# A change to a kernel

A Trainium2 kernel in raw Bass. Each change is traced through the code before it is run; then its result is given, and at the end why.

## The inputs

From the reference program:

~~~python
D_MODEL = 1024
BATCH = 1
SEQ = 256
DEPTH = 2
D_A = 512
CONV_WIDTH = 3
H_B = 4
DK_B = 128
DV_B = 128
D_BK = H_B * DK_B
D_BV = H_B * DV_B
HGRN_CHUNK = 16
G_C = 4
GC_CH = 128
D_C = G_C * GC_CH
SGU_CHUNK = 128
D_FF = 2816
N_EXPERTS = 8
TOP_K = 2
D_FF_EXPERT = 2816
N_DENSE = (DEPTH + 1) // 2
N_MOE = DEPTH // 2
N_IN = 3 * D_A + 2 * D_BK + 2 * D_BV + 2 * D_C + 3 * D_MODEL
EPS = 1e-6
LB_FLOOR = 1e-30
kernel_name = "hybrid_conv_hgrn2_gmlp_moe_adaln"
_drawn_inputs = setup_inputs
def setup_inputs(seed: int = 0) -> dict:
    key = jax.random.key(seed)
    ks = jax.random.split(key, 32)
    f32 = jnp.float32
    def nrm(k, shape, scale):
        return jax.random.normal(k, shape, f32) * scale
    return {
        "x": nrm(ks[0], (BATCH, SEQ, D_MODEL), 1.0),
        "c": nrm(ks[1], (BATCH, D_MODEL), 1.0),
        "ada_w": nrm(ks[2], (DEPTH, D_MODEL, 6 * D_MODEL), D_MODEL ** -0.5),
        "ada_b": nrm(ks[3], (DEPTH, 6 * D_MODEL), 0.02),
        "norm_mix_w": 1.0 + nrm(ks[4], (DEPTH, D_MODEL), 0.02),
        "norm_ffn_w": 1.0 + nrm(ks[5], (DEPTH, D_MODEL), 0.02),
        "w_in": nrm(ks[6], (DEPTH, D_MODEL, N_IN), D_MODEL ** -0.5),
        "conv_w": nrm(ks[7], (DEPTH, CONV_WIDTH, D_A), CONV_WIDTH ** -0.5),
        "hgrn_lb_logits": nrm(ks[8], (DEPTH, D_BK), 0.5),
        "hgrn_norm_w": 1.0 + nrm(ks[9], (DEPTH, D_BV), 0.02),
        "sgu_norm_w": 1.0 + nrm(ks[10], (DEPTH, D_C), 0.02),
        "sgu_w": nrm(ks[11], (DEPTH, G_C, SGU_CHUNK, SGU_CHUNK), SGU_CHUNK ** -0.5),
        "sgu_b": 1.0 + nrm(ks[12], (DEPTH, G_C, SGU_CHUNK), 0.1),
        "w_br_a": nrm(ks[13], (DEPTH, D_A, D_MODEL), D_A ** -0.5),
        "w_br_b": nrm(ks[14], (DEPTH, D_BV, D_MODEL), D_BV ** -0.5),
        "w_br_c": nrm(ks[15], (DEPTH, D_C, D_MODEL), D_C ** -0.5),
        "w_o": nrm(ks[16], (DEPTH, D_MODEL, D_MODEL), D_MODEL ** -0.5),
        "ffn_w1": nrm(ks[17], (N_DENSE, D_MODEL, D_FF), D_MODEL ** -0.5),
        "ffn_w3": nrm(ks[18], (N_DENSE, D_MODEL, D_FF), D_MODEL ** -0.5),
        "ffn_w2": nrm(ks[19], (N_DENSE, D_FF, D_MODEL), D_FF ** -0.5),
        "moe_router_w": nrm(ks[20], (N_MOE, D_MODEL, N_EXPERTS), D_MODEL ** -0.5),
        "moe_router_b": nrm(ks[21], (N_MOE, N_EXPERTS), 0.01),
        "moe_w1": nrm(ks[22], (N_MOE, N_EXPERTS, D_MODEL, D_FF_EXPERT), D_MODEL ** -0.5),
        "moe_w3": nrm(ks[23], (N_MOE, N_EXPERTS, D_MODEL, D_FF_EXPERT), D_MODEL ** -0.5),
        "moe_w2": nrm(ks[24], (N_MOE, N_EXPERTS, D_FF_EXPERT, D_MODEL), D_FF_EXPERT ** -0.5),
        "final_norm_w": 1.0 + nrm(ks[25], (D_MODEL,), 0.02),
    }
def setup_inputs(seed=0):
    import zlib
    import numpy as np
    out = dict(_drawn_inputs(seed))
    spreads = {}
    factors = {'hgrn_lb_logits': 3.821,
     'hgrn_norm_w': 14.009,
     'sgu_norm_w': 17.71,
     'moe_router_b': 33.455,
     'final_norm_w': 7.944,
     'norm_ffn_w': 3.29}
    for name, (base, spread) in spreads.items():
        noise = np.random.default_rng([zlib.crc32(name.encode()), seed]).standard_normal(out[name].shape)
        drawn = base * np.exp(spread * noise) if base else spread * noise
        out[name] = __import__('jax').numpy.asarray(drawn.astype(out[name].dtype))
    for name, factor in factors.items():
        out[name] = (out[name] * factor).astype(out[name].dtype)
    return out
~~~

## The kernel

This version passes the check below. Parts that the changes do not touch are left out, as marked.

~~~python
from contextlib import ExitStack
import concourse.bass as bass
# ... lines 3 to 8 stand in the diff
ALU = mybir.AluOpType
ACT = mybir.ActivationFunctionType
AX_X = mybir.AxisListType.X
T = 256
TT = T // P
D = 1024
KD = D // P
HB = 4
FF = 2816
NF = FF // P
NE = 8
# ... lines 20 to 23 left out
RING = 11
PANEL = 2048
NLEV = 9
CAP = 104
JEX = -(-T // CAP) - 1
REX = (2 * T) // (CAP + 1)
MAXI = NE + REX
COLS = {n: 512 * c for c, n in enumerate(["ab", "ac", "ah", "q", "f", "i", "g", "u", "v"])}
GATE0 = {"a": 4608, "b": 5632, "c": 6656}
HEAD_GROUPS = ["f", "q", "ab", "ac", "ah", "i", "v", "u", "g"]
BRANCHES = ["a", "c", "b"]
ADA_B, C_ROW, LB_ROW, NA_ROWS = 0, 96, 104, 112
# ... lines 36 to 42 stand in the diff
        for g in HEAD_GROUPS:
            plan += [((l, g, j), "A" if g in ("f", "ab", "ac", "i", "u") else "D") for j in range(2)]
        for b in BRANCHES:
            plan += [((l, "gate" + b, j), "A") for j in range(4)]
            plan += [((l, "y" + b, j), "D") for j in range(4)]
        plan += [((l, "wo", j), "D") for j in range(4)]
        if l == 0:
# ... lines 50 to 56 stand in the diff
    for l in range(DEPTH):
        plan += [((l, "norm1"), "A")] + [((l, "lev", j), "D") for j in range(NLEV)]
        plan += [((l, "sgu"), "D"), ((l, "o"), "D"), ((l, "ostat"), "A")]
        if l == 0:
            plan += [(("ada", s), "D") for s in (2, 3, 4)]
        plan += [((l, "norm2"), "A")]
# ... lines 63 to 69 stand in the diff
    down = 0
    for l in range(DEPTH):
        for g in HEAD_GROUPS:
            plan += [("unit", UNIT_AT[(l, g, 1)] + 1)] * 2
# ... lines 74 to 83 left out
UNITS = unit_plan()
EVENTS = event_plan()
UNIT_AT = {k: n for n, (k, _) in enumerate(UNITS)}
EVENT_AT = {k: n for n, (k, _) in enumerate(EVENTS)}
PANELS = panel_plan()
def emptied(plan, upto, who):
    return sum(1 for _, w in plan[:upto + 1] if w == who)
def program(nc, x, c, ada_w, ada_b, norm_mix_w, norm_ffn_w, w_in, conv_w, lb_logits, hgrn_norm_w,
# ... lines 92 to 94 left out
    with ExitStack() as ctx:
        def sb(name, shape, dt=F32):
            return ctx.enter_context(nc.sbuf_tensor(name, shape, dt))
        def sem(name):
# ... lines 99 to 110 stand in the diff
        masks = sb("masks", [P, NLEV - 1, P], U8)
        wT = sb("wT", [P, DEPTH, HB, P])
        sgub = sb("sgub", [P, DEPTH, HB, P])
        vecs = sb("vecs", [P, NA_ROWS + NB_ROWS])
# ... lines 115 to 118 left out
        ident = sb("ident", [P, P])
# ... lines 120 to 133 left out
        nitem = sb("nitem", [P, 1], I32)
# ... lines 135 to 137 left out
        FB, KB, QB, GB, QT, KT, ITOK, AB, AC, AH = (work[:, j, :] for j in range(10))
        VTOK, UB, GS, YB, OSQ, OSD = AB, AC, KB, FB, KT, QT
        hidden0 = work[:, 0:6, :].rearrange("p a b -> p (a b)")[:, 0:NF * T].rearrange("p (f t) -> p f t", t=T)
        xrow = sig[:, :, :].rearrange("p a b -> p (a b)").rearrange("p (t d) -> p t d", t=TT)
        stackA = merged[:, 0, 0:P]
        stackB = merged[:, 1, 0:P]
        wrow = merged[:, 2:6, :].rearrange("p a b -> p (a b)").rearrange("p (l g s) -> p l g s", l=DEPTH, g=HB)
        htok = work[:, 0:2, :]
# ... lines 146 to 153 stand in the diff
        g2bc = adacc[:, 0, :]
        fwbc = adacc[:, 1, :]
        s_small = sem("small_loaded")
        s_x = sem("x_loaded")
        s_panel = [sem(f"panel{i}_loaded") for i in range(RING)]
        s_adap = [sem(f"adapanel{i}_loaded") for i in range(2)]
        s_fw = sem("finalw_loaded")
        s_out = sem("out_stored")
        s_down = sem("down_panel_used")
# ... lines 163 to 166 left out
        s_unit = sem("unit_ready")
        s_uA = sem("act_unit_emptied")
        s_uD = sem("dve_unit_emptied")
        s_ev = sem("event_ready")
        s_eA = sem("act_event_emptied")
        s_eD = sem("dve_event_emptied")
# ... lines 173 to 178 left out
        s_h = sem("h_chunk_ready")
        s_a = sem("act_step")
        s_v = sem("dve_step")
        s_sig = sem("sigmoid_ready")
# ... lines 183 to 189 left out
        s_gw = sem("gate_rows_ready")
        s_items = sem("items_ready")
        s_prob = sem("top2_prob_ready")
        s_zero = sem("expert_buffers_zeroed")
# ... lines 194 to 199 stand in the diff
        def khalf(w, half, col):
            return w[half * 512:(half + 1) * 512, col:col + GROUP].rearrange("(k p) n -> p k n", p=P)
        def rows2(w, j):
            return w[j * 256:(j + 1) * 256, :].rearrange("(k p) n -> p k n", p=P)
        def mixer_sources(l):
            src = []
# ... lines 206 to 214 left out
        def ffn_sources(w1, w3, w2):
            src = []
            for g in range(FF // GROUP):
                src += [(4, khalf(w, h, g * GROUP)) for w in (w1, w3) for h in range(2)]
            rest = FF // GROUP * GROUP
            src += [(8, w[:, rest:FF].rearrange("(k p) n -> p k n", p=P)) for w in (w1, w3)]
            return src + [(2, rows2(w2, j)) for j in range(NF // 2)]
        N_SMALL = 12
        @block.sync
        def _(sp):
            def load(pos, k, src):
                sp.dma_start(panel(pos).rearrange("p (k n) -> p k n", k=k), src).then_inc(s_panel[pos % RING], 16)
            xr = x[0].rearrange("(t p) d -> p t d", p=P)
            sp.dma_start(xrow, xr).then_inc(s_x, 16)
# ... lines 229 to 234 left out
            for n, (k, src) in enumerate(srcs):
                pos = ADA_PANELS + n
                if pos >= RING:
                    what, count = PANELS[pos - RING]
# ... lines 239 to 276 stand in the diff
        @block.gpsimd
        def _(pool):
            step = 0
            def link(ins):
                nonlocal step
                step += 1
                ins.then_inc(s_pool, 1)
                pool.wait_ge(s_pool, step)
# ... lines 285 to 288 left out
            pool.iota(iotas[:, 0, :], pattern=[[0, P]], base=0, channel_multiplier=1).then_inc(s_const, 1)
            pool.iota(iotas[:, 1, :], pattern=[[1, P]], base=0, channel_multiplier=0).then_inc(s_const, 1)
# ... lines 291 to 302 left out
            for j in range(40):
# ... lines 304 to 309 left out
                if j == 20:
                    pool.wait_ge(s_ev, EVENT_AT[(0, "o")] + 1)
                    pool.memset(sc[:, :, :, :], 0.0).then_inc(s_sc, 1)
            pool.wait_ge(s_ev, EVENT_AT[("ada", 11)] + 1)
            pool.dma_start(fwbc, final_norm_w.rearrange("(a d) -> a d", a=1).to_broadcast([P, D])).then_inc(s_fw, 16)
            pool.wait_ge(s_uD, emptied(UNITS, UNIT_AT[(1, "wo", 3)], "D"))
# ... lines 316 to 321 stand in the diff
            def open_unit(key):
                n = units[0]
                assert UNITS[n][0] == key, (key, UNITS[n])
                if n >= 4:
                    who = UNITS[n - 4][1]
                    pe.wait_ge(s_uA if who == "A" else s_uD, emptied(UNITS, n - 4, who))
                units[0] += 1
                return psU[n % 4]
            def open_event(key):
                n = events[0]
                assert EVENTS[n][0] == key, (key, EVENTS[n])
                if n >= 2:
                    who = EVENTS[n - 2][1]
                    pe.wait_ge(s_eA if who == "A" else s_eD, emptied(EVENTS, n - 2, who))
                events[0] += 1
                return psA[2 * (n % 2)], psA[2 * (n % 2) + 1]
# ... lines 338 to 341 left out
            def arrived(pos):
                pe.wait_ge(s_panel[pos % RING], 16 * (pos // RING + 1))
            def mm(o, a, b, start, stop):
                return pe.matmul(o, a, b, start=start, stop=stop, skip_group_check=True)
# ... lines 346 to 388 left out
            def level(l, j):
# ... lines 390 to 393 left out
                banks = open_event((l, "lev", j))
# ... lines 395 to 401 left out
            def sgu_mix(l):
                pe.wait_ge(s_uD, emptied(UNITS, UNIT_AT[(l, "v", 1)], "D"))
                banks = open_event((l, "sgu"))
# ... lines 405 to 410 left out
            def attend(l):
                pe.wait_ge(s_eD, emptied(EVENTS, EVENT_AT[(l, "lev", NLEV - 1)], "D"))
                pe.wait_ge(s_uA, emptied(UNITS, UNIT_AT[(l, "i", 1)], "A"))
                banks = open_event((l, "o"))
# ... lines 415 to 422 left out
            def head_stat(l):
                pe.wait_ge(s_osq, l + 1)
                banks = open_event((l, "ostat"))
# ... lines 426 to 428 left out
            def mixer(l):
# ... lines 430 to 447 left out
                for b in BRANCHES:
# ... lines 449 to 453 left out
                    src = {"a": AH, "c": UB, "b": YB}[b]
                    pe.wait_ge(s_y, 3 * l + {"a": 1, "c": 2, "b": 3}[b])
                    for j in range(4):
# ... lines 457 to 466 left out
                        last.then_inc(s_unit, 1)
# ... lines 468 to 472 left out
                for gg in range(2):
                    for _ in project(lambda j: (l, "wo", 2 * gg + j), merged, chunk_m if gg == 0 else None):
                        pass
# ... lines 476 to 504 stand in the diff
                sums = {-(-8 * (n + 1) // 3) + 1: 5 + n for n in range(7)}
# ... lines 506 to 513 stand in the diff
                        four = list(banks)
                    else:
                        four += list(banks)
                for j in range(NF // 2):
                    pos = base + 2 * RING + j
                    arrived(pos)
                    for kk in range(2):
                        f = 2 * j + kk
                        pe.wait_ge(s_uD, emptied(UNITS, UNIT_AT[("ffn", f)], "D"))
                        w = panel(pos).rearrange("p (k n) -> p k n", k=2)
                        for m in range(KD):
                            last = mm(four[m // 2][:, (m % 2) * T:(m % 2 + 1) * T], w[:, kk, m * P:(m + 1) * P],
                                      hidden0[:, f, :], f == 0 and m % 2 == 0, f == NF - 1)
                            if f == NF - 1 and m == 3:
                                last.then_inc(s_ev, 1)
                    last.then_inc(s_down if j < NF // 2 - 1 else s_ev, 1)
            pe.wait_ge(s_const, 2)
            pe.wait_ge(s_x, 16)
            for j in range(4):
# ... lines 533 to 537 left out
                last.then_inc(s_unit, 1)
# ... lines 539 to 541 left out
            pe.transpose(bank[:, NA_ROWS:NA_ROWS + NB_ROWS], stackB[0:NB_ROWS, :],
                         ident[0:NB_ROWS, 0:NB_ROWS]).then_inc(s_unit, 1)
            for l in range(DEPTH):
                bank = open_unit(("wt", l))
                for g in range(HB):
                    last = pe.transpose(bank[:, g * P:(g + 1) * P], wrow[:, l, g, :], ident[:, :])
                last.then_inc(s_unit, 1)
# ... lines 549 to 554 stand in the diff
                    if tt == 0:
                        pe.wait_ge(s_h, 3 * KD + k + 1)
                    last = mm(bank[:, tt * NE:(tt + 1) * NE], hT[:, k, tt * P:(tt + 1) * P], rtw[:, k, :],
                              k == 0, k == KD - 1)
            last.then_inc(s_unit, 1)
# ... lines 560 to 565 left out
            mm(bank[:, 2 * NE:3 * NE], ones[:, :], route[:, 0, NE:2 * NE], False, True).then_inc(s_unit, 1)
            for key, src in (("htok", hT), ("xtok", xT)):
                for j in range(4):
                    bank = open_unit((key, j))
                    tt, half = j // 2, j % 2
# ... lines 571 to 573 left out
                    last.then_inc(s_unit, 1)
            pe.wait_ge(s_gw, 1)
            for j in range(2):
                bank = open_unit(("g2", j))
                for m in range(4):
                    last = mm(bank[:, m * P:(m + 1) * P], merged[:, 4 * j + m, 0:P], ident[:, :], True, True)
                last.then_inc(s_unit, 1)
            def gather(banks):
                for m in range(KD):
# ... lines 583 to 647 stand in the diff
            def link(ins):
                step[0] += 1
                ins.then_inc(s_a, 1)
                act.wait_ge(s_a, step[0])
            def unit(key):
                n = UNIT_AT[key]
                act.wait_ge(s_unit, n + 1)
                return psU[n % 4]
            def event(key):
                n = EVENT_AT[key]
                act.wait_ge(s_ev, n + 1)
                return psA[2 * (n % 2)], psA[2 * (n % 2) + 1]
            def copy(o, i):
                return act.activation(o, i, ACT.Copy)
# ... lines 662 to 677 left out
            for dst, src in small_loads:
                act.dma_start(dst, src).then_inc(s_small, 16)
            for j in range(4):
                copy(xT[:, 2 * j:2 * j + 2, :].rearrange("p a b -> p (a b)"), unit(("x", j))[:, :]).then_inc(s_uA, 1)
            copy(vecs[:, :], unit(("vec", 0))[:, 0:NA_ROWS + NB_ROWS]).then_inc(s_uA, 1)
            act.wait_ge(s_uA, 5)
            act.activation(cact[:, :], vecs[:, C_ROW:C_ROW + KD], ACT.Sigmoid).then_inc(s_cact, 1)
# ... lines 685 to 705 left out
            def half(buf, j):
                return buf[:, j * 512:(j + 1) * 512]
            def mixer(l):
                norm(l, 0)
                for g in HEAD_GROUPS:
                    for j in range(2):
# ... lines 712 to 722 left out
                        else:
                            if g == "u" and j == 0:
                                act.wait_ge(s_y, 3 * l + 1)
                            copy(half({"ab": AB, "ac": AC, "i": ITOK, "u": UB}[g], j), bank[:, :]).then_inc(s_uA, 1)
                        if (g, j) == ("g", 0):
                            banks = event((l, "o"))
                            act.activation(half(OSQ, 0), banks[0][:, :], ACT.Square)
                            act.activation(half(OSQ, 1), banks[1][:, :], ACT.Square).then_inc(s_osq, 1)
                for n, b in enumerate(BRANCHES):
                    for j in range(4):
                        bank = unit((l, "gate" + b, j))
                        if n == 0:
                            act.wait_ge(s_uD, emptied(UNITS, UNIT_AT[(l, "g", 1)], "D"))
                        elif n == 1:
                            act.wait_ge(s_uD, emptied(UNITS, UNIT_AT[(l, "ya", j)], "D"))
                        else:
                            act.wait_ge(s_mg, 8 * l + j + 1)
                        act.activation(sig[:, j, :], bank[:, :], ACT.Sigmoid).then_inc(s_uA, 1)
                        if n == 0 and j == 0:
                            banks = event((l, "ostat"))
                            std(half(OSD, 0), banks[0][:, :], P)
                            std(half(OSD, 1), banks[1][:, :], P).then_inc(s_eA, 1)
                norm(l, 1)
            mixer(0)
            for f in range(NF):
                bank = unit(("ffn", f))
                act.activation(sig[:, f % 4, 0:T], bank[:, 0:T], ACT.Sigmoid).then_inc(s_sig, 1)
# ... lines 750 to 752 left out
            act.activation(cur[:, 4:6], cur[:, 0:2], ACT.Sigmoid, scale=-1.0).then_inc(s_prob, 1)
            for key, dst in (("htok", htok), ("xtok", xtok)):
                for j in range(4):
                    copy(dst[:, j // 2, (j % 2) * 512:(j % 2 + 1) * 512], unit((key, j))[:, :]).then_inc(s_uA, 1)
            for j in range(2):
# ... lines 758 to 775 stand in the diff
                step[0] += 1
                act.wait_ge(s_a, step[0])
                std(vst[:, 2 + tt:3 + tt], vst[:, tt:tt + 1], D).then_inc(s_vst, 1)
        @block.vector
        def _(dve):
            step = [0]
            def link(ins):
                step[0] += 1
                ins.then_inc(s_v, 1)
            def settle():
                dve.wait_ge(s_v, step[0])
            def unit(key):
                n = UNIT_AT[key]
                dve.wait_ge(s_unit, n + 1)
                return psU[n % 4]
            def unit_done(key):
                dve.wait_ge(s_uD, emptied(UNITS, UNIT_AT[key], "D"))
            def event(key):
                n = EVENT_AT[key]
                dve.wait_ge(s_ev, n + 1)
                return psA[2 * (n % 2)], psA[2 * (n % 2) + 1]
            TTN, TS, STT = dve.tensor_tensor, dve.tensor_scalar, dve.scalar_tensor_tensor
# ... lines 798 to 831 left out
            def product(s, k):
                n = 4 * s + k // 2
                if s < 2:
                    src, ready, turn = ring[:, n, :], s_panel[n], 1
                else:
                    m = n - ADA_PANELS
                    src, ready, turn = adar[:, m % 2, :], s_adap[m % 2], m // 2 + 1
                src = src[:, (k % 2) * D:(k % 2 + 1) * D]
# ... lines 840 to 856 left out
            def modulate(s):
                l, part = s // 6, s % 6
# ... lines 859 to 872 left out
            def half(buf, j):
                return buf[:, j * 512:(j + 1) * 512]
            def prepare(l, j):
                h = 2 ** (j - 1)
                F, G, q, k, qt, kt = (b.rearrange("p (n c h) -> p n c h", c=2, h=h) for b in (FB, GB, QB, KB, QT, KT))
# ... lines 878 to 895 left out
            def keep_scores(l, j):
                banks = event((l, "lev", j))
# ... lines 898 to 913 left out
            def mixer(l):
# ... lines 915 to 982 left out
                banks = event((l, "sgu"))
# ... lines 984 to 999 left out
                banks = event((l, "o"))
# ... lines 1001 to 1044 left out
            turn = {-(-8 * (n + 1) // 3) + 2: 5 + n for n in range(7)}
# ... lines 1046 to 1059 left out
            for e in range(2):
                banks = event(f"down{e}")
# ... lines 1062 to 1073 left out
            def pair(row):
# ... lines 1075 to 1114 left out
            src, shift = 2, 1
            while shift < NO:
# ... lines 1117 to 1120 left out
                src, shift = dst, 2 * shift
# ... lines 1122 to 1134 left out
            dve.tensor_copy(itemi[:, :], items[:, :, 0]).then_inc(s_items, 1)
# ... lines 1136 to 1157 left out
                        link(ins)
                ins.then_inc(s_sel, 1)
            for ch in range(KD):
                ins = TS(merged[:, ch, 0:P], ones[:, :], mod[:, 1, 40 + ch:41 + ch], None, ALU.mult)
# ... lines 1162 to 1176 stand in the diff
                    n_link[0] += 1
                    ins.then_inc(s_v, 1)
# ... lines 1179 to 1217 stand in the diff
                TTN(oacc[:, tt, :], oacc[:, tt, :], g2bc, ALU.mult).then_inc(s_gw, 1)
            for tt in range(TT):
                dve.wait_ge(s_gw, 2 + tt)
                TTN(oacc[:, tt, :], oacc[:, tt, :], xtok[:, tt, :], ALU.add).then_inc(s_fst, 1)
# ... lines 1222 to 1245 left out
~~~

## The check

Each version is built for the chip and then run in the instruction-level simulator with its race detector on. The run must end, and the outputs must be finite and agree with the reference within bounds. A version can fail by a data race, a semaphore race, a deadlock, NaN or inf, wrong values, a read of memory that it has not written, or a refusal by the build. The simulator fills memory that was never written with NaN and refuses most reads of bytes that still belong to an earlier tile.

## Change 1, to the kernel above

~~~diff
--- before.py
+++ after.py
@@ -3,6 +3,7 @@
 from concourse import mybir
 P = 128
 F32 = mybir.dt.float32
+F32R = mybir.dt.float32r
 I32 = mybir.dt.int32
 U32 = mybir.dt.uint32
 U8 = mybir.dt.uint8
@@ -36,7 +37,22 @@
 NMIX, NFFN, CONV, HNW, SNW, NB_ROWS = 0, 16, 32, 56, 64, 72
 ADA_PANELS = 8
 DOWN0 = NF // 2 - 1
-EXP_UNITS = NF + 5
+PIECE = 1024
+GROUPS = [list(range(4 * g, min(4 * g + 4, NF))) for g in range(-(-NF // 4))]
+HID_PIECES = [8 if len(g) == 4 else 4 for g in GROUPS]
+HID = sum(HID_PIECES)
+NPC = HID + NF
+RAW = 11
+SPL = 6
+AHEAD = SPL - 1
+USED0 = SPL
+assert NPC % RAW == 0 and NPC % SPL == 0 and NPC % 3 == 0
+G_END = [sum(HID_PIECES[:g + 1]) for g in range(len(GROUPS))]
+G_W1 = [G_END[g] - HID_PIECES[g] // 2 for g in range(len(GROUPS))]
+GATHER_AT = HID + 8
+def low_part(n):
+    return ("G", n // 3 + 1) if n % 3 == 2 else ("V", n - n // 3 + (1 if n % 3 < 2 else 0))
+LOWS = {"V": 2 * NPC // 3, "G": NPC // 3}
 def unit_plan():
     plan = [(("x", j), "A") for j in range(4)] + [(("vec", 0), "A"), (("wt", 0), "D"), (("wt", 1), "D")]
     for l in range(DEPTH):
@@ -50,7 +66,7 @@
             plan += [(("ffn", j), "D") for j in range(NF)]
     plan += [("logits", "D"), ("rank", "D")]
     plan += [(("htok", j), "A") for j in range(4)] + [(("xtok", j), "A") for j in range(4)]
-    plan += [(("g2", j), "A") for j in range(2)] + [("sel0", "D")]
+    plan += [(("g2", j), "A") for j in range(2)] + [("sel0", "gates")]
     return plan
 def event_plan():
     plan = [(("ada", 0), "D"), (("ada", 1), "D")]
@@ -63,7 +79,7 @@
         if l == 0:
             plan += [(("ada", s), "D") for s in range(5, 12)]
             plan += [("down0", "D"), ("down1", "D")]
-    plan += [("gather0", "A")]
+    plan += [("gather0", "tokens")]
     return plan
 def panel_plan():
     plan = [("ada", j + 1) for j in range(ADA_PANELS)]
@@ -99,12 +115,18 @@
             return ctx.enter_context(nc.semaphore(name))
         psU = [ctx.enter_context(nc.psum_tensor(f"psU{i}", [P, 512], F32)) for i in range(4)]
         psA = [ctx.enter_context(nc.psum_tensor(f"psA{i}", [P, 512], F32)) for i in range(4)]
-        ring = sb("ring", [P, RING, PANEL])
-        adar = sb("adar", [P, 2, PANEL])
+        T_BANKS = [psA[2 * (EVENT_AT["gather0"] % 2) + j] for j in range(2)]
+        Y_BANKS = [psA[2 * ((EVENT_AT["gather0"] + 1) % 2) + j] for j in range(2)]
+        with ExitStack() as dense:
+            ring, adar, hT, merged = (dense.enter_context(nc.sbuf_tensor(n, shape, F32)) for n, shape in (
+                ("ring", [P, RING, PANEL]), ("adar", [P, 2, PANEL]), ("hT", [P, KD, T]), ("merged", [P, KD, T])))
+        moe = [("raw", [P, RAW, PIECE], F32), ("split", [P, SPL, 2, PIECE], F32R),
+               ("hidE", [P, 2, NF, CAP], F32R), ("xE", [P, 2, KD, CAP], F32R)]
+        raw, split, hidE, xE = (sb(*m) for m in moe)
+        pad = (RING + 4) * PANEL - RAW * PIECE - 2 * SPL * PIECE - 2 * (NF + KD) * CAP
+        sb("pad", [P, pad])
         adacc = sb("adacc", [P, 2, D])
         xT = sb("xT", [P, KD, T])
-        hT = sb("hT", [P, KD, T])
-        merged = sb("merged", [P, KD, T])
         sig = sb("sig", [P, 4, 512])
         work = sb("work", [P, 10, 1024])
         sc = sb("sc", [P, 3, HB, P])
@@ -146,8 +168,6 @@
         xtok = work[:, 2:4, :]
         oacc = work[:, 4:6, :]
         ye = work[:, 6, :]
-        hidE = work[:, 7:10, :].rearrange("p a b -> p (a b)")[:, 0:NF * CAP].rearrange("p (f s) -> p f s", s=CAP)
-        xE = merged[:, :, :].rearrange("p a b -> p (a b)")[:, 0:KD * CAP].rearrange("p (k s) -> p k s", s=CAP)
         scf = sc[:, :, :, :].rearrange("p a b c -> p (a b c)")
         gwT = scf[:, 0:2 * T].rearrange("p (a t) -> p a t", t=T)
         sel = scf[:, 2 * T:2 * T + 4 * CAP].rearrange("p (a t s) -> p a t s", a=2, t=TT)
@@ -194,6 +214,22 @@
         s_rt = sem("routing_ready")
         s_fin = sem("final_rows_ready")
         s_fst = sem("final_stat_ready")
+        s_raw = [sem(f"piece{i}_loaded") for i in range(RAW)]
+        s_hi = sem("act_high_parts")
+        s_lo = {"V": sem("dve_low_parts"), "G": sem("pool_low_parts")}
+        s_used = sem("pieces_used")
+        s_silu = sem("hidden_sigmoid_rows")
+        s_hrow = sem("hidden_rows_ready")
+        s_turn = sem("hidden_rows_turned")
+        s_hhi = sem("hidden_high_ready")
+        s_hlo = sem("hidden_low_ready")
+        s_gath = sem("tokens_gathered")
+        s_xhi = sem("tokens_high_ready")
+        s_xlo = sem("tokens_low_ready")
+        s_sct = sem("scatter_results")
+        s_add = sem("scatter_added")
+        s_gate = sem("gate_columns_ready")
+        s_ye = sem("expert_rows_ready")
         block = ctx.enter_context(nc.Block())
         def panel(pos):
             return ring[:, pos % RING, :]
@@ -239,38 +275,44 @@
                     sp.wait_ge(used[what], count)
                 load(pos, k, src)
             def item_sources(e):
-                return ffn_sources(moe_w1[0, bass.ds(e, 1)].rearrange("a d f -> (a d) f"),
-                                   moe_w3[0, bass.ds(e, 1)].rearrange("a d f -> (a d) f"),
-                                   moe_w2[0, bass.ds(e, 1)].rearrange("a f d -> (a f) d"))
-            def first_panels(i, e):
-                for n, (k, src) in enumerate(item_sources(e)[:RING]):
+                w1, w3 = (w[0, bass.ds(e, 1)].rearrange("a d f -> (a d) f") for w in (moe_w1, moe_w3))
+                w2 = moe_w2[0, bass.ds(e, 1)].rearrange("a f d -> (a f) d")
+                src = []
+                for g, tiles in enumerate(GROUPS):
+                    k = PIECE // (P * len(tiles))
+                    cols = slice(tiles[0] * P, (tiles[-1] + 1) * P)
+                    src += [(k, w[q * k * P:(q + 1) * k * P, cols].rearrange("(k p) n -> p k n", p=P))
+                            for w in (w1, w3) for q in range(KD // k)]
+                return src + [(1, w2[f * P:(f + 1) * P, :].rearrange("(k p) n -> p k n", p=P)) for f in range(NF)]
+            def load_piece(n, k, src):
+                sp.dma_start(raw[:, n % RAW, :].rearrange("p (k n) -> p k n", k=k), src).then_inc(s_raw[n % RAW], 16)
+            def first_pieces(i, e):
+                for n, (k, src) in enumerate(item_sources(e)[:RAW]):
                     sp.lower_ap(src)
-                    if n < RING - 1:
-                        sp.wait_ge(s_down, (i - 1) * (RING - 1) + (DOWN0 + n + 1))
-                    else:
-                        sp.wait_ge(s_ev, (i - 1) * 2 + (len(EVENTS) + 2))
-                    load(n, k, src)
-            def other_panels(i, e):
-                for n, (k, src) in enumerate(item_sources(e)[RING:]):
+                    who, count = low_part(NPC - RAW + n)
+                    sp.wait_ge(s_lo[who], (i - 1) * LOWS[who] + count)
+                    load_piece(n, k, src)
+            def other_pieces(i, e):
+                for n, (k, src) in list(enumerate(item_sources(e)))[RAW:]:
                     sp.lower_ap(src)
-                    unit = min(4 * (n // 4) + 4, NF)
-                    sp.wait_ge(s_unit, i * EXP_UNITS + (len(UNITS) + unit))
-                    load(n, k, src)
-            for n, (k, src) in enumerate(item_sources(0)[:RING]):
-                what, count = PANELS[len(PANELS) - RING + n]
+                    who, count = low_part(n - RAW)
+                    sp.wait_ge(s_lo[who], i * LOWS[who] + count)
+                    load_piece(n, k, src)
+            for n, (k, src) in enumerate(item_sources(0)[:RAW]):
+                what, count = PANELS[len(PANELS) - RING + n * PIECE // PANEL]
                 sp.wait_ge(used[what], count)
-                load(n, k, src)
+                load_piece(n, k, src)
             with sp.Fori(0, NE - 1) as e:
-                other_panels(e, e)
-                first_panels(e + 1, e + 1)
-            other_panels(NE - 1, NE - 1)
+                other_pieces(e, e)
+                first_pieces(e + 1, e + 1)
+            other_pieces(NE - 1, NE - 1)
             sp.wait_ge(s_items, 1)
             n_items = sp.value_load(nitem[0:1, 0:1], min_val=NE, max_val=MAXI)
             with sp.If(n_items > NE):
                 with sp.Fori(NE, n_items) as i:
                     e = sp.value_load(itemi[0:1, bass.ds(i, 1)], min_val=0, max_val=NE - 1)
-                    first_panels(i, e)
-                    other_panels(i, e)
+                    first_pieces(i, e)
+                    other_pieces(i, e)
             sp.wait_ge(s_fin, 2)
             sp.dma_start(out[0].rearrange("(t p) d -> p t d", p=P), oacc).then_inc(s_out, 16)
             sp.wait_ge(s_out, 16)
@@ -316,6 +358,14 @@
             pool.memset(oacc, 0.0).then_inc(s_zero, 1)
             pool.memset(ye, 0.0).then_inc(s_zero, 1)
             pool.memset(gwT[:, 0, :], 0.0).then_inc(s_zero, 1)
+            pool.wait_ge(s_items, 1)
+            n_items = pool.value_load(nitem[0:1, 0:1], min_val=NE, max_val=MAXI)
+            with pool.Fori(0, n_items) as i:
+                for n in range(NPC):
+                    if low_part(n)[0] == "G":
+                        pool.wait_ge(s_hi, i * NPC + (n + 1))
+                        pool.tensor_tensor(split[:, n % SPL, 1, :], raw[:, n % RAW, :],
+                                           split[:, n % SPL, 0, :].bitcast(F32), ALU.subtract).then_inc(s_lo["G"], 1)
         @block.tensor
         def _(pe):
             units, events, panels = [0], [0], [ADA_PANELS]
@@ -476,29 +526,28 @@
                 if l == 0:
                     ada_sum(4)
                 norm_stat((l, "norm2"), 2 * l + 2)
-            def hidden(key, rhs, width, arrive, panel_at, first_wait, after=None, open_=None):
+            def hidden(base, after):
                 for f in range(NF):
                     g, m = f // 4, f % 4
                     full = g < FF // GROUP
-                    bank = open_(f)
+                    bank = open_unit(("ffn", f))
                     for which in range(2):
                         for k in range(KD):
                             if full:
-                                n = 4 * g + 2 * which + k // 4
-                                w = panel_at(n).rearrange("p (k n) -> p k n", k=4)[:, k % 4, m * P:(m + 1) * P]
+                                n = base + 4 * g + 2 * which + k // 4
+                                w = panel(n).rearrange("p (k n) -> p k n", k=4)[:, k % 4, m * P:(m + 1) * P]
                                 fresh = m == 0 and k % 4 == 0
                             else:
-                                n = 4 * g + which
-                                w = panel_at(n).rearrange("p (k n) -> p k n", k=8)[:, k, m * P:(m + 1) * P]
+                                n = base + 4 * g + which
+                                w = panel(n).rearrange("p (k n) -> p k n", k=8)[:, k, m * P:(m + 1) * P]
                                 fresh = m == 0 and k == 0
                             if fresh:
-                                arrive(n)
+                                arrived(n)
                             if f == 0 and which == 0:
-                                first_wait(k)
-                            last = mm(bank[:, which * T:which * T + width], w, rhs[:, k, :], k == 0, k == KD - 1)
+                                pe.wait_ge(s_h, KD + k + 1)
+                            last = mm(bank[:, which * T:(which + 1) * T], w, hT[:, k, :], k == 0, k == KD - 1)
                     last.then_inc(s_unit, 1)
-                    if after:
-                        after(f)
+                    after(f)
             def dense_ffn():
                 base = panels[0]
                 take_panels(3 * RING)
@@ -506,8 +555,7 @@
                 def after(f):
                     if f in sums:
                         ada_sum(sums[f])
-                hidden("ffn", hT, T, lambda n: arrived(base + n), lambda n: panel(base + n),
-                       lambda k: pe.wait_ge(s_h, KD + k + 1), after, lambda f: open_unit(("ffn", f)))
+                hidden(base, after)
                 for key in ("down0", "down1"):
                     banks = open_event(key)
                     if key == "down0":
@@ -549,6 +597,11 @@
             mixer(0)
             dense_ffn()
             mixer(1)
+            pe.wait_ge(s_zero, 3)
+            pe.wait_ge(s_eA, emptied(EVENTS, EVENT_AT[(1, "norm2")], "A"))
+            for half in range(2):
+                last = mm(Y_BANKS[half][0:CAP, :], gwT[:, 0, 0:CAP], ye[:, half * 512:(half + 1) * 512], True, True)
+            last.then_inc(s_used, USED0)
             bank = open_unit("logits")
             for tt in range(TT):
                 for k in range(KD):
@@ -583,65 +636,83 @@
                     for tt in range(TT):
                         last = mm(banks[m // 4][:, (m % 4) * CAP:(m % 4 + 1) * CAP], htok[:, tt, m * P:(m + 1) * P],
                                   sel[:, 0, tt, :], tt == 0, tt == 1)
-                last.then_inc(s_ev, 1)
+                return last
             def turn_gates(bank):
                 for tt in range(TT):
                     last = pe.transpose(bank[0:CAP, tt * P:(tt + 1) * P], sel[:, 1, tt, :], ident[:, :])
-                last.then_inc(s_unit, 1)
+                return last
+            def scatter(j):
+                tt, half = j // 2, j % 2
+                mm(psU[j][:, :], gwT[0:CAP, 0, tt * P:(tt + 1) * P], ye[0:CAP, half * 512:(half + 1) * 512],
+                   True, True).then_inc(s_sct, 1)
             pe.wait_ge(s_sel, 1)
             pe.wait_ge(s_uA, emptied(UNITS, UNIT_AT[("htok", 3)], "A"))
-            turn_gates(open_unit("sel0"))
-            gather(open_event("gather0"))
+            turn_gates(open_unit("sel0")).then_inc(s_unit, 1)
+            gather(open_event("gather0")).then_inc(s_ev, 1)
             assert units[0] == len(UNITS) and events[0] == len(EVENTS) and panels[0] == len(PANELS)
-            U0, E0 = len(UNITS), len(EVENTS)
-            uD0, eA0, eD0 = (emptied(UNITS, U0, "D"), emptied(EVENTS, E0, "A"), emptied(EVENTS, E0, "D"))
-            base = len(PANELS)
-            def scatter(i):
-                for j in range(4):
-                    tt, half = j // 2, j % 2
-                    n = NF + j
-                    bank = psU[(U0 + n) % 4]
-                    pe.wait_ge(s_uD, i * EXP_UNITS + (uD0 + n - 3))
-                    mm(bank[:, :], gwT[0:CAP, 0, tt * P:(tt + 1) * P], ye[0:CAP, half * 512:(half + 1) * 512],
-                       True, True).then_inc(s_unit, 1)
-            pe.wait_ge(s_uA, emptied(UNITS, U0, "A"))
-            pe.wait_ge(s_zero, 3)
+            pe.wait_ge(s_uA, emptied(UNITS, len(UNITS), "A"))
             pe.wait_ge(s_items, 1)
             n_items = pe.value_load(nitem[0:1, 0:1], min_val=NE, max_val=MAXI)
             with pe.Fori(0, n_items) as i:
-                def item_arrived(n):
-                    pe.wait_ge(s_panel[n % RING], i * 48 + 16 * ((base + n) // RING + 1))
-                def item_unit(f):
-                    pe.wait_ge(s_uD, i * EXP_UNITS + (uD0 + (f - 3 if f > 3 else 0)))
-                    return psU[(U0 + f) % 4]
-                def tokens_in(k):
-                    if k == 0:
-                        pe.wait_ge(s_eA, i + eA0)
-                hidden("item", xE, CAP, item_arrived, lambda n: panel(n), tokens_in, None, item_unit)
-                scatter(i)
+                def piece(n, stationary, outs):
+                    who, count = low_part(n)
+                    pe.wait_ge(s_lo[who], i * LOWS[who] + count)
+                    for xs, ws in ((0, 0), (0, 1), (1, 0)):
+                        for o, k, cols, first, end in outs:
+                            last = mm(o, stationary(xs, k), split[:, n % SPL, ws, cols],
+                                      first and xs == 0 and ws == 0, end and xs == 1)
+                    last.then_inc(s_used, 1)
+                def turn(g):
+                    pe.wait_ge(s_hrow, i * len(GROUPS) + (g + 1))
+                    if g >= 2:
+                        pe.wait_ge(s_hlo, i * len(GROUPS) + (g - 1))
+                    for m in range(len(GROUPS[g])):
+                        last = pe.transpose(T_BANKS[g % 2][:, m * CAP:(m + 1) * CAP],
+                                            sig[0:CAP, 2 + g % 2, m * P:(m + 1) * P], ident[0:CAP, 0:CAP])
+                    last.then_inc(s_turn, 1)
+                n = 0
+                for g, tiles in enumerate(GROUPS):
+                    width = len(tiles) * P
+                    if g == 0:
+                        pe.wait_ge(s_xlo, i + 1)
+                    elif g == 1:
+                        pe.wait_ge(s_gate, i + 1)
+                    else:
+                        pe.wait_ge(s_hrow, i * len(GROUPS) + (g - 1))
+                    for which in range(2):
+                        o = psU[2 * (g % 2) + which][0:CAP, 0:width]
+                        per = PIECE // width
+                        for q in range(KD // per):
+                            piece(n, lambda xs, k: xE[:, xs, k, :],
+                                  [(o, q * per + kk, slice(kk * width, (kk + 1) * width),
+                                    q == 0 and kk == 0, q == KD // per - 1 and kk == per - 1) for kk in range(per)])
+                            n += 1
+                    if g:
+                        turn(g - 1)
+                pe.wait_ge(s_ye, i + 1)
+                for j in range(2):
+                    scatter(j)
+                turn(len(GROUPS) - 1)
+                for j in range(2, 4):
+                    scatter(j)
                 pe.wait_ge(s_sel, i + 2)
-                pe.wait_ge(s_uD, i * EXP_UNITS + (uD0 + NF + 1))
-                turn_gates(psU[(U0 + NF + 4) % 4])
-                pe.wait_ge(s_eA, i + eA0)
-                gather((psA[2 * (E0 % 2)], psA[2 * (E0 % 2) + 1]))
-                pair = (psA[2 * ((E0 + 1) % 2)], psA[2 * ((E0 + 1) % 2) + 1])
-                pe.wait_ge(s_eD, i + eD0)
-                for j in range(NF // 2):
-                    item_arrived(2 * RING + j)
-                    for kk in range(2):
-                        f = 2 * j + kk
-                        pe.wait_ge(s_uD, i * EXP_UNITS + (uD0 + f + 1))
-                        w = panel(2 * RING + j).rearrange("p (k n) -> p k n", k=2)
-                        for half in range(2):
-                            last = mm(pair[half][0:CAP, :], hidE[:, f, :], w[:, kk, half * 512:(half + 1) * 512],
-                                      f == 0, f == NF - 1)
-                    last.then_inc(s_down if j < NF // 2 - 1 else s_ev, 1)
-            pe.wait_ge(s_eD, n_items + eD0)
-            pe.wait_ge(s_uD, n_items * EXP_UNITS + uD0)
+                pe.wait_ge(s_add, i * 4 + 1)
+                turn_gates(psU[0]).then_inc(s_sct, 1)
+                for f in range(NF):
+                    if n == GATHER_AT:
+                        pe.wait_ge(s_gate, i + 2)
+                        gather(psU[0:2]).then_inc(s_gath, 1)
+                    if f % 4 == 0:
+                        pe.wait_ge(s_hlo, i * len(GROUPS) + (f // 4 + 1))
+                    piece(n, lambda xs, k: hidE[:, xs, k, :],
+                          [(Y_BANKS[half][0:CAP, :], f, slice(half * 512, (half + 1) * 512), f == 0, f == NF - 1)
+                           for half in range(2)])
+                    n += 1
+            pe.wait_ge(s_ye, n_items + 1)
+            pe.wait_ge(s_gate, n_items + 1)
+            pe.wait_ge(s_xlo, n_items + 1)
             for j in range(4):
-                tt, half = j // 2, j % 2
-                mm(psU[(U0 + NF + j) % 4][:, :], gwT[0:CAP, 0, tt * P:(tt + 1) * P],
-                   ye[0:CAP, half * 512:(half + 1) * 512], True, True).then_inc(s_unit, 1)
+                scatter(j)
         @block.scalar
         def _(act):
             step = [0]
@@ -758,18 +829,43 @@
                 copy(g2bc[:, j * 512:(j + 1) * 512], unit(("g2", j))[:, :]).then_inc(s_uA, 1)
             def tokens(banks):
                 for j in range(2):
-                    last = copy(xE[:, 4 * j:4 * j + 4, :].rearrange("p a b -> p (a b)"), banks[j][:, 0:4 * CAP])
-                last.then_inc(s_eA, 1)
+                    last = copy(xE[:, 0, 4 * j:4 * j + 4, :].rearrange("p a b -> p (a b)"), banks[j][:, 0:4 * CAP])
+                last.then_inc(s_xhi, 1)
+            def expert_rows():
+                for half in range(2):
+                    last = copy(ye[0:CAP, half * 512:(half + 1) * 512], Y_BANKS[half][0:CAP, :])
+                last.then_inc(s_ye, 1)
             tokens(event("gather0"))
-            U0, E0 = len(UNITS), len(EVENTS)
             act.wait_ge(s_items, 1)
             n_items = act.value_load(nitem[0:1, 0:1], min_val=NE, max_val=MAXI)
             with act.Fori(0, n_items) as i:
-                for f in range(NF):
-                    act.wait_ge(s_unit, i * EXP_UNITS + (U0 + f + 1))
-                    act.activation(sig[:, f % 4, 0:CAP], psU[(U0 + f) % 4][:, 0:CAP], ACT.Sigmoid).then_inc(s_sig, 1)
-                act.wait_ge(s_ev, i * 2 + (E0 + 1))
-                tokens((psA[2 * (E0 % 2)], psA[2 * (E0 % 2) + 1]))
+                def sigmoid_rows(g):
+                    width = len(GROUPS[g]) * P
+                    act.wait_ge(s_used, i * NPC + (USED0 + G_W1[g]))
+                    act.activation(sig[0:CAP, g % 2, 0:width], psU[2 * (g % 2)][0:CAP, 0:width],
+                                   ACT.Sigmoid).then_inc(s_silu, 1)
+                def tiles_high(g):
+                    tiles = GROUPS[g]
+                    act.wait_ge(s_turn, i * len(GROUPS) + (g + 1))
+                    copy(hidE[:, 0, tiles[0]:tiles[-1] + 1, :].rearrange("p a b -> p (a b)"),
+                         T_BANKS[g % 2][:, 0:len(tiles) * CAP]).then_inc(s_hhi, 1)
+                for n in range(NPC):
+                    act.wait_ge(s_raw[n % RAW], i * (16 * NPC // RAW) + 16 * (n // RAW + 1))
+                    act.wait_ge(s_used, i * NPC + (USED0 + n - SPL + 1))
+                    copy(split[:, n % SPL, 0, :], raw[:, n % RAW, :]).then_inc(s_hi, 1)
+                    if n == AHEAD:
+                        act.wait_ge(s_used, i * NPC + USED0)
+                        expert_rows()
+                    for g in range(len(GROUPS)):
+                        if n == G_W1[g] - 1 + AHEAD:
+                            sigmoid_rows(g)
+                        if n == (G_END[g + 1] - 1 + AHEAD if g < len(GROUPS) - 1 else HID + AHEAD):
+                            tiles_high(g)
+                    if n == GATHER_AT - 1 + AHEAD:
+                        act.wait_ge(s_gath, i + 1)
+                        tokens(psU[0:2])
+            act.wait_ge(s_used, n_items * NPC + USED0)
+            expert_rows()
             for tt in range(TT):
                 act.wait_ge(s_fst, tt + 1)
                 act.activation(work[:, 7 + tt, :], oacc[:, tt, :], ACT.Square, accum_out=vst[:, tt:tt + 1]).then_inc(s_a, 1)
@@ -1162,15 +1258,19 @@
             ins.then_inc(s_gw, 1)
             select(items[:, 0, :], None)
             bank = unit("sel0")
-            dve.tensor_copy(gwT[0:CAP, 1, :], bank[0:CAP, 0:T]).then_inc(s_uD, 1)
+            dve.tensor_copy(gwT[0:CAP, 1, :], bank[0:CAP, 0:T]).then_inc(s_gate, 1)
+            def tokens_low(banks):
+                for j in range(2):
+                    x_hi, x_lo = (xE[:, part, 4 * j:4 * j + 4, :].rearrange("p a b -> p (a b)") for part in range(2))
+                    last = TTN(x_lo, banks[j][:, 0:4 * CAP], x_hi.bitcast(F32), ALU.subtract)
+                last.then_inc(s_xlo, 1)
+            dve.wait_ge(s_xhi, 1)
+            tokens_low(event("gather0"))
             dve.wait_ge(s_zero, 3)
             dve.wait_ge(s_items, 1)
-            U0, E0 = len(UNITS), len(EVENTS)
-            uD0 = emptied(UNITS, U0, "D")
-            sig0 = 2 * 4 + NF
             n_items = dve.value_load(nitem[0:1, 0:1], min_val=NE, max_val=MAXI)
             before = step[0]
-            STEPS = NF + 10
+            STEPS = len(GROUPS) + 9
             with dve.Fori(0, n_items) as i:
                 n_link = [0]
                 def ilink(ins):
@@ -1179,39 +1279,60 @@
                 def isettle():
                     dve.wait_ge(s_v, i * STEPS + (before + n_link[0]))
                 link, settle = ilink, isettle
-                for f in range(NF):
-                    bank = psU[(U0 + f) % 4]
-                    dve.wait_ge(s_unit, i * EXP_UNITS + (U0 + f + 1))
-                    dve.wait_ge(s_sig, i * NF + (sig0 + f + 1))
-                    link(TTN(sig[:, f % 4, 0:CAP], sig[:, f % 4, 0:CAP], bank[:, 0:CAP], ALU.mult))
+                def hidden_rows(g):
+                    width = len(GROUPS[g]) * P
+                    one = psU[2 * (g % 2)][0:CAP, 0:width]
+                    three = psU[2 * (g % 2) + 1][0:CAP, 0:width]
+                    dve.wait_ge(s_silu, i * len(GROUPS) + (g + 1))
+                    s = sig[0:CAP, g % 2, 0:width]
+                    link(TTN(s, s, one, ALU.mult))
+                    dve.wait_ge(s_used, i * NPC + (USED0 + G_END[g]))
                     settle()
-                    TTN(hidE[:, f, :], sig[:, f % 4, 0:CAP], bank[:, T:T + CAP], ALU.mult).then_inc(s_uD, 1)
-                    if f == 1:
+                    TTN(sig[0:CAP, 2 + g % 2, 0:width], s, three, ALU.mult).then_inc(s_hrow, 1)
+                def tiles_low(g):
+                    tiles = GROUPS[g]
+                    dve.wait_ge(s_hhi, i * len(GROUPS) + (g + 1))
+                    h_hi, h_lo = (hidE[:, part, tiles[0]:tiles[-1] + 1, :].rearrange("p a b -> p (a b)")
+                                  for part in range(2))
+                    TTN(h_lo, T_BANKS[g % 2][:, 0:len(tiles) * CAP], h_hi.bitcast(F32), ALU.subtract).then_inc(s_hlo, 1)
+                def add_rows(j):
+                    dve.wait_ge(s_sct, i * 5 + (j + 1))
+                    o = oacc[:, j // 2, (j % 2) * 512:(j % 2 + 1) * 512]
+                    TTN(o, o, psU[j][:, :], ALU.add).then_inc(s_add, 1)
+                LAST = len(GROUPS) - 1
+                for n in range(NPC):
+                    if low_part(n)[0] == "V":
+                        dve.wait_ge(s_hi, i * NPC + (n + 1))
+                        TTN(split[:, n % SPL, 1, :], raw[:, n % RAW, :], split[:, n % SPL, 0, :].bitcast(F32),
+                            ALU.subtract).then_inc(s_lo["V"], 1)
+                    for g in range(len(GROUPS)):
+                        if n == G_END[g] + 3:
+                            hidden_rows(g)
+                        if n == (G_END[g + 1] if g < LAST else HID + 1) + 3:
+                            tiles_low(g)
+                    if n == G_END[0] + 5:
                         select(items[:, bass.ds(i + 1, 1), :].rearrange("p a b -> p (a b)"), i + 1)
-                for j in range(4):
-                    tt, part = j // 2, j % 2
-                    n = NF + j
-                    dve.wait_ge(s_unit, i * EXP_UNITS + (U0 + n + 1))
-                    o = oacc[:, tt, part * 512:(part + 1) * 512]
-                    TTN(o, o, psU[(U0 + n) % 4][:, :], ALU.add).then_inc(s_uD, 1)
-                link(dve.tensor_copy(gwT[0:CAP, 0, :], gwT[0:CAP, 1, :]))
-                settle()
-                n = NF + 4
-                dve.wait_ge(s_unit, i * EXP_UNITS + (U0 + n + 1))
-                dve.tensor_copy(gwT[0:CAP, 1, :], psU[(U0 + n) % 4][0:CAP, 0:T]).then_inc(s_uD, 1)
-                dve.wait_ge(s_ev, i * 2 + (E0 + 2))
-                pair_ = (psA[2 * ((E0 + 1) % 2)], psA[2 * ((E0 + 1) % 2) + 1])
-                link(dve.tensor_copy(ye[0:CAP, 0:512], pair_[0][0:CAP, :]))
-                dve.tensor_copy(ye[0:CAP, 512:1024], pair_[1][0:CAP, :]).then_inc(s_eD, 1)
-                assert n_link[0] == STEPS
+                    if n == HID + 3:
+                        for j in range(2):
+                            add_rows(j)
+                    if n == HID + 4:
+                        for j in range(2, 4):
+                            add_rows(j)
+                        dve.wait_ge(s_add, i * 4 + 4)
+                        link(dve.tensor_copy(gwT[0:CAP, 0, :], gwT[0:CAP, 1, :]))
+                        settle()
+                        dve.wait_ge(s_sct, i * 5 + 5)
+                        dve.tensor_copy(gwT[0:CAP, 1, :], psU[0][0:CAP, 0:T]).then_inc(s_gate, 1)
+                    if n == GATHER_AT + 4:
+                        dve.wait_ge(s_xhi, i + 2)
+                        tokens_low(psU[0:2])
+                assert n_link[0] == STEPS, n_link
             dve.wait_ge(s_v, n_items * STEPS + before)
-            dve.wait_ge(s_uD, n_items * EXP_UNITS + uD0)
             for j in range(4):
-                tt, part = j // 2, j % 2
-                dve.wait_ge(s_unit, n_items * EXP_UNITS + (U0 + j + 1))
-                o = oacc[:, tt, part * 512:(part + 1) * 512]
-                TTN(o, o, psU[(U0 + NF + j) % 4][:, :], ALU.add).then_inc(s_uD, 1)
-            dve.wait_ge(s_uD, n_items * EXP_UNITS + (uD0 + 4))
+                dve.wait_ge(s_sct, n_items * 5 + (j + 1))
+                o = oacc[:, j // 2, (j % 2) * 512:(j % 2 + 1) * 512]
+                TTN(o, o, psU[j][:, :], ALU.add).then_inc(s_add, 1)
+            dve.wait_ge(s_add, n_items * 4 + 4)
             dve.wait_ge(s_uA, emptied(UNITS, len(UNITS), "A"))
             dve.wait_ge(s_fw, 16)
             for tt in range(TT):
~~~

### Trace

1. The diff, hunk by hunk.
   - Constants: `F32R`, GROUPS, HID, NPC, RAW, SPL, `low_part`.
   - Plans: `sel0` and `gather0` get new owners.
   - SBUF: `raw`, `split`, `hidE`, `xE` and `pad` are placed over ring, adar, hT and merged.
   - New semaphores, from `s_raw` to `s_ye`.
   - SP: weights are loaded in 1024-column pieces.
   - Pool: a loop makes a third of the low parts.
   - PE: `hidden` serves only the dense layer; a dummy matmul gives `s_used` 6; the item loop is rewritten.
   - ACT: high parts, sigmoids, tiles, rows of `ye`.
   - DVE: low parts, hidden rows, scatter adds, gates.

2. Constants. NF = 22 gives six groups, 5 of 4 and 1 of 2. HID_PIECES = 8,8,8,8,8,4, so HID = 44 and NPC = 66, divisible by 11, 6 and 3. G_END = 8,16,24,32,40,44; G_W1 = 4,12,20,28,36,42; GATHER_AT = 52. `low_part`: 0→V1, 1→V2, 2→G1, 3→V3, 65→G22, 64→V44. LOWS = 44 and 22 agree.

3. Space. Old floats: 15·2048 = 30720. New: 11264 + 12288 + 4576 + 1664 = 29792, and pad = 928 restores 30720. The total does not grow.

4. Who held the overlaid bytes? `raw` covers ring slots 0 to 5.5. Piece n waits for `PANELS[len(PANELS) - RING + n * PIECE // PANEL]`, the last panel in slot n//2: piece 0→slot 0, piece 10→slot 5, its first half. `split` covers ring 5.5 to 11 and the first half of adar slot 0. Its first ACT copy needs `s_used` ≥ 1, which only the dummy after `mixer(1)` gives. PE matmuls complete in program order, so ring readers are done, and the DVE products from adar fed earlier PE sums. `hidE` and `xE` lie over adar, hT and merged; `xE` is first written after `gather0`, which PE issues after logits, htok and g2. Closed.

5. Dummy. `mm(Y_BANKS[half][0:CAP, :], gwT[:, 0, 0:CAP], ye...)` waits `s_zero` ≥ 3, so both operands are zeros, and `s_eA` for (1, norm2), the event before `gather0`, whose banks are exactly Y_BANKS. Its result is zero, so item 0's `expert_rows` puts zeros in `ye`. The increment of 6 on a matmul is unusual; the Trainium skill names 1 for compute semaphores and does not say that the builder refuses more. A residual risk.

6. Piece layout. A full group has k = 2 and q = 0..3; `per` = 2, and the stationary index q·2+kk equals the loaded row chunk. The last group has k = 4, q = 0..1, width 256. w2 pieces are 128 rows of 1024, and two halves go to two banks. Start is set only for the first chunk with xs = ws = 0, one group per bank; end only with xs = 1. Hi·hi, hi·lo and lo·hi are summed. The F32R operands are written as F32R by ACT, DVE and Pool, and both matmul operands share the dtype. Pool touches only SBUF.

7. Rings. ACT copy n needs `s_used` ≥ 66i + n + 1, which means piece n−6 is used: n = 6 asks 7 = dummy 6 + piece 0. DVE and Pool write the low half after `s_hi` ≥ n+1, so they inherit that. `s_raw` grows 96 per item; n = 65 asks 96i + 96. SP reloads piece n after the low part of n−11, which itself followed the ACT read; across items it uses 55+n. Closed.

8. PSUM at the first item. Units: 7 + 46 + 22 + 46 + 2 + 8 + 2 + 1 = 134, so `sel0` is unit 133 in psU[1]. Group 0 writes psU[0] and psU[1]. Does it pass the DVE read of `sel0`? It waits `s_xlo` ≥ 1, from a DVE op queued after that copy on a strict FIFO. g2 sits in psU[3] and psU[0], covered by `s_uA`. Group 1 waits `s_gate`. Closed.

9. PSUM later. Group g ≥ 2 waits `s_hrow` ≥ g−1, the rows of g−2. Scatter 0,1 follow `turn(4)`, which needed rows 4; scatter 2,3 follow `turn(5)`. `turn_gates` into psU[0] needs `s_add` ≥ 4i+1. The gather into psU[0:2] needs `s_gate` ≥ i+2, which follows all four adds. `turn(g)` needs low tiles g−2 for its T bank. ACT reads bank psU[0] while PE fills psU[1], different banks; DVE reads after `s_silu`, `s_used`, `s_hhi`, `s_xhi` or `s_sct`, so no two engines meet in one bank.

10. SBUF hazards. Rows g are written to `sig[2 + g % 2]` after `s_used` reaches G_END[g]; PE's `turn(g-2)` precedes group g. Sigmoid g overwrites sig[g%2] after group g began, hence after rows g−2. `ye` is rewritten at n = 5 after all earlier pieces, and PE waits `s_ye` before scattering and before Y is restarted. `select` at n = 13 follows rows 0 (n = 11), past the previous gather's read of `sel`. `gwT[0]` is copied after `s_sct` 4, and `settle()` precedes overwriting `gwT[1]`.

11. Deadlock, the tight spots. DVE n = 19: tiles_low(0) waits ACT's tiles_high(0), issued after hi(20). Hi(20) needs piece 14 used, and turn(0) needs piece 15 and rows 0 (DVE n = 11); all low parts to 19 are issued. It proceeds. DVE n = 47: tiles_low(4) needs hi(48), so piece 42, then turn(4) after piece 43 with rows 4 from n = 43. Then rows 5, then adds 0 and 1, whose scatters need only `s_ye`. DVE n = 48: tiles_low(5) needs hi(49), piece 43, and turn(5), which has rows 5. The gate copy needs `s_sct` 5, whose `turn_gates` needs add 0 and `s_sel` from n = 13. Open at each point.

12. The gather at n = 52 needs the gate copy of DVE n = 48. ACT tokens at n = 56 need hi(56), piece 50, and the gather; DVE tokens_low at 56 follows. No cycle.

13. Step counts. The old total NF+10 was 22 links, one gate, one `ye` and so 8 in `select`; the new one is 6 + 1 + 8 = 15 = STEPS. Part of `select` lies in omitted lines and cannot be examined. Tail: `s_sct` 5N+1..4, `s_add` 4N+4, `s_ye` N+1 all match.

14. Forecast. No fault is found on the printed lines. The riskiest new access is the first `split` write over the dense ring, closed by `act.wait_ge(s_used, i * NPC + (USED0 + n - SPL + 1))` behind the dummy. The remaining risk is a builder rule on the 6-step increment, on F32R operands, or on handles used after their scope. A pass is expected.

Verdict before the run: it passes the check (chance of passing: 77 in 100).

### Result

The version passed the check.

## Why change 1 passed

A near version failed with a data race:

~~~text
PsumBankConflict: PSUM bank conflict (core 0): Activation READ(psU2) and the earlier PE WRITE(psU2) both use PSUM bank 2, partitions 0-31, and nothing orders them: the earlier instruction is PE instruction #2458 and engine Activation is only synchronized with PE instructions through #2439.
Prior Instruction I-4609 :  PE Matmult out=[dt.float32@psU2_set+256:[[512, 104], [1, 256]]] in=[dt.float32r@split_set+3584:[[12288, 128], [1, 256]], dt.float32r@xE_set+624:[[1664, 128], [1, 104]]] start_tensor_calc=False stop_tensor_calc=False tile_size=(128, 128) tile_position=(0, 0) 
[cut]
~~~

From that version to this one (the hunks that bear on the fault; 5 others are left out):

~~~diff
--- before.py
+++ after.py
@@ -681,8 +681,5 @@
                         pe.wait_ge(s_hrow, i * len(GROUPS) + (g - 1))
                     for which in range(2):
-                        if width == 512:
-                            o = psU[2 * (g % 2) + which][0:CAP, :]
-                        else:
-                            o = psU[2 * (g % 2)][0:CAP, which * width:(which + 1) * width]
+                        o = psU[2 * (g % 2) + which][0:CAP, 0:width]
                         per = PIECE // width
                         for q in range(KD // per):
@@ -1285,6 +1283,5 @@
                     width = len(GROUPS[g]) * P
                     one = psU[2 * (g % 2)][0:CAP, 0:width]
-                    three = psU[2 * (g % 2) + 1][0:CAP, :] if width == 512 else \
-                        psU[2 * (g % 2)][0:CAP, width:2 * width]
+                    three = psU[2 * (g % 2) + 1][0:CAP, 0:width]
                     dve.wait_ge(s_silu, i * len(GROUPS) + (g + 1))
                     s = sig[0:CAP, g % 2, 0:width]
~~~

The place that could most easily have broken is group 5, the last and narrow one. Its two products need only 256 columns each, so both would fit in one PSUM bank. `sigmoid_rows` starts after `USED0 + G_W1[g]`, which is 42 used pieces, and reads `psU[2 * (g % 2)]`, here `psU[2]`. PE meanwhile runs pieces 42 and 43 of the second product.

`o = psU[2 * (g % 2) + which][0:CAP, 0:width]` sends that product to `psU[3]`, and `three` reads it there.

The near version put it in `psU[2]` from column 256. The message shows that write: `psU2_set+256`, 256 wide, with `xE_set+624` (k = 6, xs = 0) and `split_set+3584` (slot 1, low half, third chunk). That fits piece 43. Counting 12 matmuls for piece 42 and the seventh of piece 43 gives 19, the distance from #2439 to #2458. The Activation read is not printed in full; it is likely this sigmoid.

The deciding rule is in the message and in the Trainium skill's PSUM page: two engines must be ordered per bank and 32-partition quadrant, even on disjoint columns. For the wide groups the near version already used two banks.

The trace in hindsight. The forecast was right. Step 9 decided it: "ACT reads bank psU[0] while PE fills psU[1], different banks". It states this for the even groups; the same expression gives `psU[2]` and `psU[3]` for group 5, the case the near version broke. The result settles the doubts of steps 5 and 14: the increment of 6 on a matmul, the F32R operands and the handles used after their scope all pass the build. Step 13 took the 8 links of `select` from the old total, because part of that function is left out, and step 4 relied on unprinted `adar` readers. What the near version would do on a chip is not run.

To carry over. When a consumer on another engine may start on one matmul result while PE still writes the next, check that the two results lie in different PSUM banks, above all in a narrower last group where both would fit in one.
